# A change to a kernel

A Trainium2 kernel in Tile. Each change is traced through the code before it is run; then its result is given, and at the end why.

## The inputs

From the reference program:

~~~python
D_MODEL = 1024
BATCH = 1
SEQ = 512
DEPTH = 1
FOX_HEADS = 8
FOX_HEAD_DIM = 64
FOX_WIDTH = FOX_HEADS * FOX_HEAD_DIM
FOX_Q_BLOCK = 128
MOBA_HEADS = 8
MOBA_HEAD_DIM = 64
MOBA_WIDTH = MOBA_HEADS * MOBA_HEAD_DIM
MOBA_BLOCK = 256
MOBA_TOPK = 3
MOBA_Q_CHUNK = 16
MLSTM_HEADS = 4
MLSTM_QK_DIM = 64
MLSTM_V_DIM = 128
MLSTM_QK_WIDTH = MLSTM_HEADS * MLSTM_QK_DIM
MLSTM_V_WIDTH = MLSTM_HEADS * MLSTM_V_DIM
MLSTM_CHUNK = 64
MLSTM_CONV = 4
N_BRANCHES = 3
BRANCH_WIDTH = 512
RMS_EPS = 1e-6
NEG = -1e30
SPLIT_SIZES = (
    FOX_WIDTH, FOX_WIDTH, FOX_WIDTH, FOX_WIDTH, FOX_HEADS,
    MOBA_WIDTH, MOBA_WIDTH, MOBA_WIDTH, MOBA_WIDTH,
    2 * MLSTM_QK_WIDTH, MLSTM_V_WIDTH, MLSTM_V_WIDTH, MLSTM_V_WIDTH,
    MLSTM_HEADS, MLSTM_HEADS,
    N_BRANCHES * D_MODEL,
)
IN_WIDTH = int(sum(SPLIT_SIZES))
SPLIT_POINTS = tuple(int(v) for v in np.cumsum(SPLIT_SIZES)[:-1])
kernel_name = "hybrid_fox_moba_mlstm_gated_parallel"
_drawn_inputs = setup_inputs
def setup_inputs(seed: int = 0) -> dict:
    key = jax.random.key(seed)
    ks = jax.random.split(key, 12)
    f32 = jnp.float32
    x = jax.random.normal(ks[0], (BATCH, SEQ, D_MODEL), f32)
    norm_g = 1.0 + 0.02 * jax.random.normal(ks[1], (DEPTH, D_MODEL), f32)
    w_in = jax.random.normal(ks[2], (DEPTH, D_MODEL, IN_WIDTH), f32) * D_MODEL ** -0.5
    fox_b_f = (jnp.linspace(1.0, 4.0, FOX_HEADS, dtype=f32)[None, :]
               + 0.05 * jax.random.normal(ks[3], (DEPTH, FOX_HEADS), f32))
    mlstm_conv_w = jax.random.normal(ks[4], (DEPTH, MLSTM_CONV, 2 * MLSTM_QK_WIDTH), f32) * MLSTM_CONV ** -0.5
    mlstm_b_i = 0.1 * jax.random.normal(ks[5], (DEPTH, MLSTM_HEADS), f32)
    mlstm_b_f = (jnp.linspace(3.0, 6.0, MLSTM_HEADS, dtype=f32)[None, :]
                 + 0.05 * jax.random.normal(ks[6], (DEPTH, MLSTM_HEADS), f32))
    mlstm_head_g = 1.0 + 0.02 * jax.random.normal(ks[7], (DEPTH, MLSTM_V_WIDTH), f32)
    w_branch = jax.random.normal(ks[8], (DEPTH, N_BRANCHES, BRANCH_WIDTH, D_MODEL), f32) * BRANCH_WIDTH ** -0.5
    w_out = jax.random.normal(ks[9], (DEPTH, D_MODEL, D_MODEL), f32) * (0.5 * D_MODEL ** -0.5)
    final_norm_g = 1.0 + 0.02 * jax.random.normal(ks[10], (D_MODEL,), f32)
    return {"x": x, "norm_g": norm_g, "w_in": w_in, "fox_b_f": fox_b_f,
            "mlstm_conv_w": mlstm_conv_w, "mlstm_b_i": mlstm_b_i, "mlstm_b_f": mlstm_b_f,
            "mlstm_head_g": mlstm_head_g, "w_branch": w_branch, "w_out": w_out,
            "final_norm_g": final_norm_g}
def setup_inputs(seed=0):
    import zlib
    import numpy as np
    out = dict(_drawn_inputs(seed))
    spreads = {}
    factors = {'norm_g': 7.118, 'mlstm_b_i': 8.0, 'mlstm_head_g': 8.0, 'final_norm_g': 2.92}
    for name, (base, spread) in spreads.items():
        noise = np.random.default_rng([zlib.crc32(name.encode()), seed]).standard_normal(out[name].shape)
        drawn = base * np.exp(spread * noise) if base else spread * noise
        out[name] = __import__('jax').numpy.asarray(drawn.astype(out[name].dtype))
    for name, factor in factors.items():
        out[name] = (out[name] * factor).astype(out[name].dtype)
    return out
~~~

## The kernel

This version passes the check below.

~~~python
from contextlib import ExitStack
import concourse.bass as bass
import concourse.tile as tile
from concourse import mybir
from concourse.masks import make_identity
from concourse._compat import with_exitstack
F32 = mybir.dt.float32
F32R = mybir.dt.float32r
AF = mybir.ActivationFunctionType
ALU = mybir.AluOpType
PSUM = bass.MemoryType.PSUM
DRAM = bass.MemoryType.DRAM
P = 128
S = 512
D = 1024
NB = S // P
KD = D // P
HD = 64
BW = 512
KB = BW // P
UC = 256
Q = 32
DEEP = 4
EPS = 1e-6
NEG = -1e30
BIG = 3e38
W_RAW = 2
W_SPLIT = 3
AHEAD = 3
FETCH = 5
UNIT = 6 * KD * S
A_Q, A_K, A_V, A_Z, A_F = 0, 512, 1024, 1536, 2048
B_Q, B_K, B_V, B_Z = 2056, 2568, 3080, 3592
C_QK, C_V, C_O, C_Z, C_I, C_F = 4104, 4616, 5128, 5640, 6152, 6156
GATES = 6160
R_CF, R_CI, R_AF = 0, 32, 64
LO = 8
NR = R_AF + 8
@with_exitstack
def hybrid_kernel(ctx: ExitStack, tc: tile.TileContext, x, norm_g, w_in, fox_b_f, mlstm_conv_w,
                  mlstm_b_i, mlstm_b_f, mlstm_head_g, w_branch, w_out, final_norm_g, out):
    nc = tc.nc
    x, out = x[0], out[0]
    w_in_v = w_in[0].rearrange("(k p) c -> p k c", p=P)
    w_out_v = w_out[0].rearrange("(k p) c -> p k c", p=P)
    w_br_v = [w_branch[0, n].rearrange("(k p) c -> p k c", p=P) for n in range(3)]
    const = ctx.enter_context(tc.tile_pool(name="const", bufs=1))
    hn_pool = ctx.enter_context(tc.tile_pool(name="hn", bufs=1))
    wpool = ctx.enter_context(tc.tile_pool(name="w", bufs=1))
    ypool = ctx.enter_context(tc.tile_pool(name="y", bufs=1))
    ev = ctx.enter_context(tc.tile_pool(name="ev", bufs=4))
    small = ctx.enter_context(tc.tile_pool(name="small", bufs=8))
    dram = ctx.enter_context(tc.tile_pool(name="scratch", bufs=1, space=DRAM))
    ps_pj = ctx.enter_context(tc.tile_pool(name="ps_pj", bufs=3, space=PSUM))
    ps_s = ctx.enter_context(tc.tile_pool(name="ps_s", bufs=2, space=PSUM))
    ps_t = ctx.enter_context(tc.tile_pool(name="ps_t", bufs=2, space=PSUM))
    ps_o = ctx.enter_context(tc.tile_pool(name="ps_o", bufs=1, space=PSUM))
    def split(hi, lo, src, scale=1.0):
        nc.scalar.activation(hi, src, AF.Copy, scale=scale)
        if scale == 1.0:
            nc.vector.tensor_tensor(lo, src, hi.bitcast(F32), ALU.subtract)
        else:
            nc.vector.scalar_tensor_tensor(lo, src, scale, hi.bitcast(F32), op0=ALU.mult, op1=ALU.subtract)
    deep = [False]
    class Unit:
        def __init__(self, view, c0, nk=KD, pool=None):
            self.view, self.c0, self.nk, self.pool = view, c0, nk, pool
            self.halves = [None] * (nk // 4)
            self.raws = [None] * (nk // 4)
        def fetch(self, h):
            raw = wpool.tile([P, 4, UC], F32, name="w_raw", bufs=W_RAW)
            (nc.gpsimd if deep[0] else nc.sync).dma_start(raw, self.view[:, 4 * h:4 * h + 4, self.c0:self.c0 + UC])
            self.raws[h] = raw
        def load(self, h, eng=None):
            if self.halves[h] is not None:
                return
            if self.raws[h] is None:
                self.fetch(h)
            pool, bufs = (self.pool or split_pool)[0]
            raw = self.raws[h]
            hi = pool.tile([P, 4, UC], F32R, name="w_hi", bufs=bufs)
            lo = pool.tile([P, 4, UC], F32R, name="w_lo", bufs=bufs)
            nc.scalar.activation(hi, raw, AF.Copy)
            (eng or nc.vector).tensor_tensor(lo, raw, hi.bitcast(F32), ALU.subtract)
            self.halves[h] = hi, lo
    class Piece:
        def __init__(self, j, first, add, chain=None):
            self.j, self.first, self.add, self.chain = j, first, add, chain
            self.halves, self.raws = [None], [None]
        def src(self, r, c):
            k = 4 * r + 2 * self.j
            return w_out_v[:, k:k + 2, c * BW:(c + 1) * BW]
        def fetch(self, h):
            if self.first is None:
                raw = self.chain.raws[0]
            else:
                pool, name, bufs = (wpool, "w_raw", W_RAW) if self.chain is None else self.chain[0]
                raw = pool.tile([P, 4, UC], F32, name=name, bufs=bufs)
                nc.sync.dma_start(wide(raw), self.src(*self.first))
            for q in self.add:
                nc.gpsimd.dma_start(wide(raw), self.src(*q), accum_op=ALU.add)
            self.raws[0] = raw
        load = Unit.load
        pool = None
    def wide(t):
        return t.rearrange("p (k a) c -> p k (a c)", k=2)
    split_pool = [(wpool, W_SPLIT)]
    queue = []
    look = [1, 1]
    def ahead(u, h):
        i = queue.index((u, h))
        for w, hw in queue[i:i + look[0]]:
            w.load(hw)
        for w, hw in queue[i + look[0]:i + look[1]]:
            if w.raws[hw] is None:
                w.fetch(hw)
    def proj_cols(u, act_hi, act_lo, evac):
        banks = [ps_pj.tile([P, S], F32, name="pj") for _ in range(2)]
        for h in range(u.nk // 4):
            ahead(u, h)
            hi, lo = u.halves[h]
            for b in range(2):
                cs = slice(b * P, b * P + P)
                bank = banks[b]
                for kk in range(4):
                    k = 4 * h + kk
                    nc.tensor.matmul(bank, hi[:, kk, cs], act_hi(k), start=k == 0, stop=False)
                    nc.tensor.matmul(bank, hi[:, kk, cs], act_lo(k), start=False, stop=False)
                    nc.tensor.matmul(bank, lo[:, kk, cs], act_hi(k), start=False, stop=k == u.nk - 1)
                    if k == u.nk - 1:
                        evac(b, bank)
                    yield 3 * S
    def proj_rows(u, act_hi, act_lo, evac, per=2):
        for tp in range(NB // per):
            bank = ps_pj.tile([P, per, UC], F32, name="pj")
            for t in range(per):
                tb = per * tp + t
                reg = bank[:, t]
                ts_ = slice(tb * P, tb * P + P)
                for h in range(2):
                    ahead(u, h)
                    hi, lo = u.halves[h]
                    for kk in range(4):
                        k = 4 * h + kk
                        nc.tensor.matmul(reg, act_hi(k)[:, ts_], hi[:, kk], start=k == 0, stop=False)
                        nc.tensor.matmul(reg, act_hi(k)[:, ts_], lo[:, kk], start=False, stop=False)
                        nc.tensor.matmul(reg, act_lo(k)[:, ts_], hi[:, kk], start=False, stop=k == KD - 1)
                        if k == KD - 1 and t == per - 1:
                            evac(tp, bank)
                        yield 3 * UC
    def run(*mains):
        for m in mains:
            for _ in m:
                pass
    def weave(mains, total, side, part=1.0):
        done, at = 0, 0
        for m in mains:
            for cost in m:
                at += cost
                while done < len(side) and at * len(side) >= part * total * (done + 1):
                    side[done]()
                    done += 1
        for f in side[done:]:
            f()
    ident = const.tile([P, P], F32, name="ident")
    make_identity(nc, ident)
    eps_t = const.tile([P, 1], F32, name="eps_t")
    nc.gpsimd.memset(eps_t, EPS)
    mhalf = const.tile([P, 1], F32, name="mhalf")
    nc.gpsimd.memset(mhalf, -0.5)
    ones_r = const.tile([P, P], F32R, name="ones_r")
    nc.vector.tensor_scalar(ones_r, ident, 0.0, 1.0, op0=ALU.mult, op1=ALU.add)
    h_hi = hn_pool.tile([P, KD, S], F32R, name="h_hi")
    h_lo = hn_pool.tile([P, KD, S], F32R, name="h_lo")
    hh = lambda k: h_hi[:, k]
    hl = lambda k: h_lo[:, k]
    a_col = const.tile([P, NB, 4], F32, name="a_col")
    NGV = KB + 4 * KB
    gv = const.tile([P, NGV], F32, name="gv")
    gv4 = const.tile([P, KB], F32, name="gv4")
    scr = dram.tile([16, S], F32, name="scr")
    scr_r = dram.tile([4, S], F32, name="scr_r")
    merged = hn_pool.tile([P, KD, S], F32, name="merged")
    phase = ExitStack()
    att = phase.enter_context(tc.tile_pool(name="att", bufs=1))
    def new_bias():
        return att.tile([P, S], F32, name="bias", bufs=4)
    b_f = const.tile([NR, 1], F32, name="b_f")
    nc.vector.memset(b_f, 0.0)
    w_f = ev.tile([P, S], F32, name="ev")[:, 0:KD * 16].rearrange("p (k c) -> p k c", c=16)
    ctx.enter_context(tc.manual_schedule(engines={mybir.EngineType.PE}))
    def gate_rows():
        w_fs = att.tile([P, KD, NR + LO], F32R, name="ptl1", bufs=2)
        nc.vector.tensor_scalar(w_fs, h_hi[:, :, S - NR - LO:S].bitcast(F32), 0.0, None, op0=ALU.mult)
        for c, r, n in ((4, R_CF, 4), (0, R_CI, 4), (8, R_AF, 8)):
            split(w_fs[:, :, r:r + n], w_fs[:, :, r + LO:r + LO + n], w_f[:, :, c:c + n])
        fps = ps_pj.tile([P, S], F32, name="pj")
        for k in range(KD):
            nc.tensor.matmul(fps[0:NR + LO], w_fs[:, k], hh(k), start=k == 0, stop=False)
            nc.tensor.matmul(fps[0:NR + LO], w_fs[:, k], hl(k), start=False, stop=k == KD - 1)
        pre, shifted, lg, ones_s = (new_bias() for _ in range(4))
        cum = ev.tile([P, S], F32, name="ev")
        nc.scalar.activation(pre[0:NR + LO], fps[0:NR + LO], AF.Copy)
        nc.sync.dma_start(shifted[0:NR], pre[LO:LO + NR])
        nc.vector.scalar_tensor_tensor(pre[0:NR], pre[0:NR], b_f, shifted[0:NR], op0=ALU.add, op1=ALU.add)
        nc.scalar.activation(lg[0:NR], pre[0:NR], AF.Abs)
        nc.scalar.activation(lg[0:NR], lg[0:NR], AF.Exp, scale=-1.0)
        nc.scalar.activation(lg[0:NR], lg[0:NR], AF.Ln, bias=1.0)
        nc.vector.scalar_tensor_tensor(lg[0:NR], pre[0:NR], 0.0, lg[0:NR], op0=ALU.min, op1=ALU.subtract)
        nc.gpsimd.memset(ones_s, 1.0)
        nc.vector.tensor_tensor_scan(cum[0:NR], ones_s[0:NR], lg[0:NR], 0.0, op0=ALU.mult, op1=ALU.add)
        af = slice(R_AF, R_AF + 8)
        nc.scalar.activation(lg[af], cum[af], AF.Copy, scale=-1.0)
        nc.sync.dma_start(scr[0:8], lg[af])
        a_row, nm, em = shifted[0:4], ones_s[0:4], lg[0:4]
        nc.scalar.activation(a_row, pre[R_CI:R_CI + 4], AF.Copy)
        nc.vector.tensor_tensor(a_row, a_row, cum[0:4], ALU.subtract)
        nc.vector.tensor_tensor_scan(nm, a_row, a_row, 0.0, op0=ALU.max, op1=ALU.max)
        nc.vector.tensor_scalar(nm, nm, -1.0, None, op0=ALU.mult)
        nc.sync.dma_start(scr[8:12], nm)
        nc.vector.tensor_tensor(em, nm, cum[0:4], ALU.subtract)
        nc.scalar.activation(em, em, AF.Exp)
        nc.sync.dma_start(scr[12:16], em)
        def columns():
            aps = ps_o.tile([P, S], F32, name="po")
            for b in range(NB):
                nc.tensor.transpose(aps[:, 4 * b:4 * b + 4], a_row[:, b * P:(b + 1) * P], ident[0:4, 0:4])
            nc.vector.tensor_copy(a_col, aps[:, 0:4 * NB].rearrange("p (b h) -> p b h", h=4))
        return columns
    def rows(e):
        return slice(HD * e, HD * e + HD), slice(HD - HD * e, P - HD * e)
    def make_q(src, scale, name):
        res = []
        for e in range(2):
            r, o = rows(e)
            t = stk.tile([P, S], F32R, name=name)
            nc.scalar.activation(t[r], src[r], AF.Copy, scale=scale)
            nc.vector.scalar_tensor_tensor(t[o], src[r], scale, t[r].bitcast(F32),
                                           op0=ALU.mult, op1=ALU.subtract)
            res.append(t)
        return res
    def make_k(src, scale, name):
        res = []
        for e in range(2):
            r, o = rows(e)
            th = stk.tile([P, S], F32R, name=name + "h")
            tl = stk.tile([P, S], F32R, name=name + "l")
            nc.scalar.activation(th[r], src[r], AF.Copy, scale=scale)
            nc.vector.scalar_tensor_tensor(tl[r], src[r], scale, th[r].bitcast(F32),
                                           op0=ALU.mult, op1=ALU.subtract)
            nc.gpsimd.dma_start(th[o].bitcast(F32), th[r].bitcast(F32))
            nc.gpsimd.dma_start(tl[o].bitcast(F32), tl[r].bitcast(F32))
            res.append((th, tl))
        return res
    def silu2(bank, tag="zs"):
        z = att.tile([P, S], F32, name=tag, bufs=4)
        t = ev.tile([P, S], F32, name="ev")
        nc.scalar.activation(t, bank, AF.Tanh, scale=0.5)
        nc.vector.scalar_tensor_tensor(z, t, 1.0, bank, op0=ALU.add, op1=ALU.mult)
        return z
    def new_y():
        return (ypool.tile([P, S], F32R, name="y_hi", bufs=6),
                ypool.tile([P, S], F32R, name="y_lo", bufs=6))
    class Group:
        def __init__(self, g, cq, ck, cv, cz, bias, ys):
            self.g, self.bias, self.ys = g, bias, ys
            self.q, self.k, self.z = [], [], []
            self.u = {n: Unit(w_in_v, c + g * UC) for n, c in (("q", cq), ("k", ck), ("v", cv), ("z", cz))}
        def units(self, order):
            return [self.u[n] for n in order]
        def mains(self, order):
            return [getattr(self, "proj_" + n)() for n in order]
        def proj_q(self):
            def evac(b, bank):
                self.q += make_q(bank, HD ** -0.5, "sq_")
            yield from proj_cols(self.u["q"], hh, hl, evac)
        def proj_k(self):
            def evac(b, bank):
                self.k += make_k(bank, 1.0, "sk_")
            yield from proj_cols(self.u["k"], hh, hl, evac)
        def proj_z(self):
            yield from proj_cols(self.u["z"], hh, hl, lambda b, bank: self.z.append(silu2(bank)))
        def proj_v(self):
            self.v = att.tile([P, NB, 2, 2 * P], F32R, name="v", bufs=2)
            def evac(tp, bank):
                src = bank.rearrange("p t (r a b) -> p (t r) a b", r=2, b=HD)
                v = self.v[:, 2 * tp:2 * tp + 2].rearrange("p t r c -> p (t r) c")
                hi = v.rearrange("p r (a b) -> p r a b", b=HD)[:, :, 0:4:3, :]
                lo = v[:, :, HD:3 * HD].rearrange("p r (a b) -> p r a b", b=HD)
                nc.scalar.activation(hi, src, AF.Copy)
                nc.vector.tensor_tensor(lo, src, hi.bitcast(F32), ALU.subtract)
            yield from proj_rows(self.u["v"], hh, hl, evac)
        def scores(self, n):
            h, half = divmod(n, 2)
            if half == 0:
                self.bt = self.bias(4 * self.g + h)
            whole, diag = self.bt
            kh, kl = self.k[h]
            self.pr[n] = []
            for i in (2 * half, 2 * half + 1):
                w = (i + 1) * P
                sp = ps_s.tile([P, S], F32, name="sp")
                qs = self.q[h][:, i * P:(i + 1) * P]
                nc.tensor.matmul(sp[:, :w], qs, kh[:, :w], start=True, stop=False)
                nc.tensor.matmul(sp[:, :w], qs, kl[:, :w], start=False, stop=True)
                if half:
                    pr = att.tile([P, S], F32, name="pr", bufs=2)
                else:
                    if i == 0:
                        pr0 = att.tile([P, 2, 2 * P], F32, name="pr0")
                    pr = pr0[:, i]
                nmax = small.tile([P, 1], F32, name="nmax")
                if diag is None:
                    nc.vector.tensor_tensor_reduce(pr[:, :w], sp[:, :w], whole[:, S - w:S], -1.0, BIG,
                                                   ALU.add, ALU.min, nmax)
                else:
                    dmax = small.tile([P, 1], F32, name="dmax") if i else nmax
                    ds_ = slice(w - P, w)
                    nc.vector.tensor_tensor_reduce(pr[:, ds_], sp[:, ds_], diag[:, ds_], -1.0, BIG,
                                                   ALU.add, ALU.min, dmax)
                    if i:
                        nc.vector.tensor_tensor_reduce(pr[:, :w - P], sp[:, :w - P], whole[:, :w - P], -1.0,
                                                       dmax, ALU.add, ALU.min, nmax)
                den = small.tile([P, 1], F32, name="den")
                nc.scalar.activation(pr[:, :w], pr[:, :w], AF.Exp, bias=nmax, scale=-1.0, accum_out=den)
                rden = small.tile([P, 1], F32, name="rden")
                nc.vector.reciprocal(rden, den)
                nc.scalar.activation(pr[:, :w], pr[:, :w], AF.Copy, scale=rden)
                self.pr[n].append(pr)
        def transposes(self, n):
            half = n % 2
            c = (4 * half + 3) * Q
            pth = att.tile([P, 4, c], F32R, name=f"pth{half}", bufs=1)
            ptl = att.tile([P, 4, c], F32R, name=f"ptl{half}", bufs=2)
            tr = att.tile([P, 4, c], F32, name=f"tr{half}")
            at = 0
            for pr in self.pr.pop(n):
                nj = 2 * half + 1 + (at > 0)
                nc.vector.transpose(tr[:, :, at:at + nj * Q].rearrange("p b (j k) -> p b j k", k=Q),
                                    pr[:, :nj * P].rearrange("p (j b k) -> p b j k", b=4, k=Q))
                at += nj * Q
            raw = ptl.bitcast(F32)
            turned = dram.tile([4, Q, 4, c], F32, name=f"turned{half}", bufs=2)
            nc.sync.dma_start(turned.rearrange("a k b c -> (a k) b c"), tr)
            for b in range(4):
                nc.sync.dma_start(raw[b * Q:(b + 1) * Q], turned[:, :, b].rearrange("a k c -> k a c"))
            nc.scalar.activation(pth, raw, AF.Copy)
            nc.vector.tensor_tensor(ptl, raw, pth.bitcast(F32), ALU.subtract)
            self.pt[n] = pth, ptl
        def values(self, n):
            h, half = divmod(n, 2)
            p, e = divmod(h, 2)
            pth, ptl = self.pt.pop(n)
            if half == 0:
                self.po = ps_o.tile([P, S], F32, name="po")
            po = self.po
            last = 2 * half + 1
            n0 = last * Q
            for j in range(last + 1):
                o0 = P if j == last else 0
                reg = po[:, half * 2 * P + o0:(half + 1) * 2 * P]
                vj = self.v[:, j, p, e * P:e * P + P]
                for t in (pth, ptl):
                    if j == last:
                        src = t[:, :, n0 + j * Q:n0 + (j + 1) * Q]
                    else:
                        src = bass.AP(t.tensor, t.offset + j * Q, [t.ap[0], [n0, 2], t.ap[1], [1, Q]])
                    nc.tensor.matmul(reg, vj, src, start=j == 0 and t is pth, stop=j == last and t is ptl)
            if half == 1:
                r, o = rows(e)
                if e == 0:
                    self.comb = ev.tile([P, S], F32, name="ev")
                comb = self.comb
                nc.scalar.activation(comb[r], po[o], AF.Copy)
                nc.vector.tensor_tensor(comb[r], po[r], comb[r], ALU.add)
                if e == 1:
                    nc.vector.scalar_tensor_tensor(comb, comb, 0.5, self.z[p], op0=ALU.mult, op1=ALU.mult)
                    y = new_y()
                    split(y[0], y[1], comb)
                    self.ys.append(y)
        def side(self):
            self.pr, self.pt = {}, {}
            steps = []
            for n in range(8 + DEEP):
                if n < 8:
                    steps.append(lambda n=n: self.scores(n))
                if 0 < n < 9:
                    steps.append(lambda n=n: self.transposes(n - 1))
                if n >= DEEP:
                    steps.append(lambda n=n: self.values(n - DEEP))
            return steps
    def row_bcast(row):
        t = new_bias()
        nc.gpsimd.dma_start(t, scr[row:row + 1, :].partition_broadcast(P))
        return t
    def add_mask(t, sign):
        d = new_bias()
        nc.gpsimd.affine_select(out=d.rearrange("p (a b) -> p a b", b=P), in_=t.rearrange("p (a b) -> p a b", b=P),
                                pattern=[[0, NB], [-sign, P]], compare_op=ALU.is_ge, fill=NEG, base=0,
                                channel_multiplier=sign)
        return d
    def fox_bias(h):
        whole = row_bcast(h)
        return whole, add_mask(whole, 1)
    def moba_bias(h):
        t = new_bias()
        nc.gpsimd.iota(t, pattern=[[1, S]], base=P - S, channel_multiplier=-1,
                       allow_small_or_imprecise_dtypes=True)
        nc.gpsimd.affine_select(out=t, in_=t, pattern=[[-1, S]], compare_op=ALU.is_ge,
                                fill=NEG, base=S - P, channel_multiplier=1)
        nc.vector.tensor_scalar(t, t, 2.0 ** -(h + 1), None, op0=ALU.mult)
        return t, None
    class Merge:
        def __init__(self, n, ys, emit):
            self.ys, self.emit = ys, emit
            self.g = [Unit(w_in_v, GATES + n * D + u * UC) for u in range(D // UC)]
            self.b = [Unit(w_br_v[n], u * UC, KB) for u in range(D // UC)]
        def units(self):
            return [u for pair in zip(self.g, self.b) for u in pair]
        def main(self):
            for u in range(D // UC):
                ts_ = []
                def gate(b, bank):
                    t = ev.tile([P, S], F32, name="ev")
                    nc.scalar.activation(t, bank, AF.Tanh, scale=0.5)
                    ts_.append(t)
                yield from proj_cols(self.g[u], hh, hl, gate)
                yield from proj_cols(self.b[u], lambda k: self.ys[k][0], lambda k: self.ys[k][1],
                                     lambda b, bank: self.emit(2 * u + b, ts_[b], bank))
    def emit_first(d, t, b):
        nc.vector.scalar_tensor_tensor(merged[:, d], t, 1.0, b, op0=ALU.add, op1=ALU.mult)
    def emit_add(d, t, b):
        nc.vector.scalar_tensor_tensor(t, t, 1.0, b, op0=ALU.add, op1=ALU.mult)
        nc.vector.tensor_tensor(merged[:, d], merged[:, d], t, ALU.add)
    def fold(t, out):
        u, v = slice(0, HD), slice(HD, P)
        nc.vector.tensor_tensor(t[u], t[u], t[v], ALU.add)
        nc.scalar.activation(out[u], t[u], AF.Copy)
        nc.vector.tensor_tensor(out[v], t[u], out[u].bitcast(F32), ALU.subtract)
        return out
    class Mlstm:
        def __init__(self, ys):
            self.ys = ys
            self.q, self.k, self.v, self.o, self.z = [], [], [], [], []
            self.u = {n + str(i): Unit(w_in_v, c + i * UC) for i in range(2)
                      for n, c in (("x", C_QK), ("v", C_V), ("o", C_O), ("z", C_Z))}
        def units(self, order):
            return [self.u[n] for n in order]
        def mains(self, order):
            return [getattr(self, "proj_" + n[0])(int(n[1])) for n in order]
        def proj_x(self, i):
            def evac(b, bank):
                blk = 2 * i + b
                wv = lambda j: gv[:, KB + j * KB + blk:KB + j * KB + blk + 1]
                acc = ev.tile([P, S], F32, name="ev")
                nc.scalar.activation(acc, bank, AF.Copy, scale=wv(3))
                for j in (2, 1, 0):
                    sh = 3 - j
                    nc.vector.scalar_tensor_tensor(acc[:, sh:], bank[:, :S - sh], wv(j), acc[:, sh:],
                                                   op0=ALU.mult, op1=ALU.add)
                t = ev.tile([P, S], F32, name="ev")
                nc.scalar.activation(t, acc, AF.Tanh, scale=0.5)
                nc.vector.scalar_tensor_tensor(acc, t, 1.0, acc, op0=ALU.add, op1=ALU.mult)
                if i == 0:
                    self.q += make_k(acc, 0.5, "sk_")
                else:
                    self.k += make_q(acc, 0.5 * HD ** -0.5, "sq_")
            yield from proj_cols(self.u[f"x{i}"], hh, hl, evac)
        def proj_v(self, i):
            v = att.tile([P, NB, 2, 2 * P], F32R, name="v", bufs=2)
            self.v.append(v)
            def evac(tp, bank):
                vt = v[:, 2 * tp:2 * tp + 2].rearrange("p t r c -> p (t r) c")
                split(vt[:, :, 0:P], vt[:, :, P:2 * P], bank.rearrange("p t (r c) -> p (t r) c", r=2))
            yield from proj_rows(self.u[f"v{i}"], hh, hl, evac)
        def proj_o(self, i):
            def evac(b, bank):
                t = att.tile([P, S], F32, name="so", bufs=4)
                nc.scalar.activation(t, bank, AF.Tanh, scale=0.5)
                self.o.append(t)
            yield from proj_cols(self.u[f"o{i}"], hh, hl, evac)
        def proj_z(self, i):
            yield from proj_cols(self.u[f"z{i}"], hh, hl, lambda b, bank: self.z.append(silu2(bank)))
        def weights(self, m):
            h, j = divmod(m, NB)
            if j == 0:
                self.nmb = row_bcast(8 + h)
                self.nmd = add_mask(self.nmb, -1)
            nmb, nmd = self.nmb, self.nmd
            qh, ql = self.q[h]
            t0 = j * P
            n = S - t0
            ks = self.k[h][:, t0:t0 + P]
            sp = ps_s.tile([P, S], F32, name="sp")
            nc.tensor.matmul(sp[:, :n], ks, qh[:, t0:], start=True, stop=False)
            nc.tensor.matmul(sp[:, :n], ks, ql[:, t0:], start=False, stop=True)
            w = att.tile([P, S], F32, name="pr", bufs=2)
            bias = a_col[:, j, h:h + 1]
            nc.scalar.activation(w[:, 0:P], nmd[:, t0:t0 + P], AF.Exp, bias=bias)
            if n > P:
                nc.scalar.activation(w[:, P:n], nmb[:, t0 + P:], AF.Exp, bias=bias)
            nc.vector.tensor_tensor(w[:, :n], sp[:, :n], w[:, :n], ALU.mult)
            wh = att.tile([P, S], F32R, name=("pth1", "wh")[m % 2], bufs=(1, 1)[m % 2])
            wl = att.tile([P, S], F32R, name="ptl1", bufs=2)
            split(wh[:, :n], wl[:, :n], w[:, :n])
            self.w[m] = wh, wl
            if j == 0:
                self.sum = ev.tile([P, S], F32, name="ev")
                nc.gpsimd.tensor_copy(self.sum, w)
            else:
                nc.vector.tensor_tensor(self.sum[:, t0:], self.sum[:, t0:], w[:, :n], ALU.add)
            if j == NB - 1:
                self.sums[h] = fold(self.sum, att.tile([P, S], F32R, name="tr1"))
        def values(self, m):
            h, j = divmod(m, NB)
            t0 = j * P
            n = S - t0
            wh, wl = self.w.pop(m)
            if j == 0:
                self.num = ps_o.tile([P, S], F32, name="po")
            num = self.num
            v = self.v[h // 2]
            vh, vl = v[:, j, h % 2, 0:P], v[:, j, h % 2, P:2 * P]
            nc.tensor.matmul(num[:, t0:], vh, wh[:, :n], start=j == 0, stop=False)
            nc.tensor.matmul(num[:, t0:], vh, wl[:, :n], start=False, stop=False)
            nc.tensor.matmul(num[:, t0:], vl, wh[:, :n], start=False, stop=j == NB - 1)
            if j == NB - 1:
                den = ps_t.tile([P, S], F32, name="pt")
                nc.tensor.matmul(den, ones_r, self.sums.pop(h), start=True, stop=True)
                nc.scalar.activation(self.dall[32 * h:32 * h + 32], den[32 * h:32 * h + 32], AF.Abs)
                u = self.o[h]
                nc.vector.scalar_tensor_tensor(u, u, 1.0, num, op0=ALU.add, op1=ALU.mult)
                sq = ev.tile([P, S], F32, name="ev")
                nc.scalar.activation(sq, u, AF.Square, scale=0.5)
                self.sq = fold(sq, att.tile([P, S], F32R, name="pr0"))
        def squares(self, h):
            ms = ps_t.tile([P, S], F32, name="pt")
            nc.tensor.matmul(ms, ones_r, self.sq, start=True, stop=True)
            hr = slice(32 * h, 32 * h + 32)
            nc.scalar.activation(self.msall[hr], ms[hr], AF.Copy, scale=1.0 / P)
        def finish(self):
            dall = self.dall
            em_all = new_bias()
            for h in range(4):
                nc.sync.dma_start(em_all[32 * h:32 * h + 32], scr[12 + h:13 + h].partition_broadcast(32))
            nc.vector.tensor_tensor(dall, dall, em_all, ALU.max)
            nc.vector.scalar_tensor_tensor(dall, dall, EPS, dall, op0=ALU.mult, op1=ALU.mult)
            nc.vector.tensor_tensor(dall, dall, self.msall, ALU.add)
            nc.scalar.activation(dall, dall, AF.Sqrt)
            nc.vector.reciprocal(dall, dall)
            for h in range(4):
                nc.sync.dma_start(scr_r[h:h + 1], dall[32 * h:32 * h + 1])
            for h in range(4):
                u = self.o[h]
                r = new_bias()
                nc.sync.dma_start(r, scr_r[h:h + 1].partition_broadcast(P))
                nc.vector.scalar_tensor_tensor(u, u, gv4[:, h:h + 1], self.z[h], op0=ALU.mult, op1=ALU.mult)
                nc.vector.tensor_tensor(u, u, r, ALU.mult)
                y = new_y()
                split(y[0], y[1], u)
                self.ys.append(y)
        def side(self):
            self.w, self.sums = {}, {}
            def start():
                self.dall, self.msall = new_bias(), new_bias()
                self.weights(0)
            steps = [start]
            for m in range(4 * NB):
                h, j = divmod(m, NB)
                if m + 1 < 4 * NB:
                    steps.append(lambda m=m: self.weights(m + 1))
                steps.append(lambda m=m: self.values(m))
                if j == 1 and h:
                    steps.append(lambda h=h: self.squares(h - 1))
            steps += [lambda: None] * 2
            steps.append(lambda: self.squares(3))
            steps.append(self.finish)
            return steps
    ys_a, ys_b, ys_c = [], [], []
    fox = [Group(g, A_Q, A_K, A_V, A_Z, fox_bias, ys_a) for g in range(2)]
    moba = [Group(g, B_Q, B_K, B_V, B_Z, moba_bias, ys_b) for g in range(2)]
    mlstm = Mlstm(ys_c)
    merge_a = Merge(0, ys_a, emit_first)
    merge_c = Merge(2, ys_c, emit_add)
    m_order = ("o0", "o1", "v0", "z0", "x0", "x1", "v1", "z1")
    room = [[], [], [], []]
    own = [Piece(j, (0, 0), [(1, 0)], room[j]) for j in range(2)]
    lone = [Piece(j, (1, 1), [], room[2 + j]) for j in range(2)]
    two = [Piece(j, None, [(1, 1)], own[j]) for j in range(2)]
    pieces = ([own[0], lone[0], own[1], lone[1]] + two
              + [Piece(j, None, [(1, 0)], lone[j]) for j in range(2)]
              + [Piece(j, None, [(0, 1)], two[j]) for j in range(2)]
              + [Piece(j, (0, 0), []) for j in range(2)] + [Piece(j, (0, 1), []) for j in range(2)])
    def emit_last(d, t, b):
        emit_add(d, t, b)
        if d % 2:
            combine(d // 2)
        if d in (2, 4):
            for w in pieces[d - 2:d]:
                w.fetch(0)
    merge_b = Merge(1, ys_b, emit_last)
    order = (fox[0].units("vqkz") + fox[1].units("vzqk") + mlstm.units(m_order) + merge_a.units()
              + moba[0].units("vqkz") + moba[1].units("vzqk") + merge_c.units())
    order += merge_b.units()
    queue_out = [(w, 0) for w in pieces]
    queue += [(u, h) for u in order for h in range(u.nk // 4)] + queue_out
    def prologue():
        with tc.tile_pool(name="init", bufs=1) as init:
            first, second = fox[0].u["v"], fox[0].u["q"]
            warm = init.tile([P, 1], F32, name="warm")
            idle = init.tile([P, S], F32R, name="idle")
            nc.vector.memset(idle.bitcast(F32), 0.0)
            spin = ps_s.tile([P, S], F32, name="sp")
            def keep_busy(n):
                for _ in range(n):
                    nc.tensor.matmul(spin, idle[:, 0:P], idle, start=True, stop=True)
            xs = [init.tile([P, D], F32, name=f"x{t}") for t in range(NB)]
            g8, sel = init.tile([KD, P], F32, name="g8"), init.tile([P, KD, P], F32R, name="sel")
            g8s = init.tile([P, P], F32R, name="g8s")
            one, two = slice(0, KD), slice(32, 32 + KD)
            g8v = norm_g[0].rearrange("(k p) -> k p", p=P)
            for t in range(NB):
                nc.sync.dma_start(xs[t], x[t * P:(t + 1) * P])
                if t < 2:
                    first.fetch(t)
            g_in = [ps_o.tile([P, BW], F32, name="po"), ps_pj.tile([P, BW], F32, name="pj")]
            by_hand = ExitStack()
            by_hand.enter_context(tc.manual_schedule(engines={
                mybir.EngineType.Activation, mybir.EngineType.DVE, mybir.EngineType.Pool}))
            nc.scalar.dma_start(g8, g8v)
            nc.vector.memset(g8s.bitcast(F32), 0.0)
            nc.vector.tensor_tensor(sel, ident[:, 0:KD, None].to_broadcast([P, KD, P]),
                                    ident[:, 32:32 + KD, None].to_broadcast([P, KD, P]), ALU.add)
            nc.scalar.activation(warm, eps_t, AF.Square)
            nc.scalar.activation(g8s[one], g8, AF.Copy)
            nc.vector.tensor_tensor(g8s[two], g8, g8s[one].bitcast(F32), ALU.subtract)
            def spread(c):
                for kk in range(4):
                    k = 4 * c + kk
                    reg = g_in[c][:, kk * P:(kk + 1) * P]
                    nc.tensor.matmul(reg, sel[:, k], g8s, start=True, stop=True)
            keep_busy(7)
            spread(0)
            keep_busy(0)
            spread(1)
            keep_busy(1)
            for h in range(2):
                second.fetch(h)
            gr = merged[0:NGV, KD - 1, 0:P]
            nc.sync.dma_start(w_f[:, :, 0:8], w_in_v[:, :, C_I:C_I + 8])
            nc.sync.dma_start(w_f[:, :, 8:16], w_in_v[:, :, A_F:A_F + 8])
            nc.sync.dma_start(b_f[R_CF:R_CF + 4], mlstm_b_f.rearrange("o h -> h o"))
            nc.sync.dma_start(b_f[R_CI:R_CI + 4], mlstm_b_i.rearrange("o h -> h o"))
            nc.sync.dma_start(b_f[R_AF:R_AF + 8], fox_b_f.rearrange("o h -> h o"))
            nc.sync.dma_start(gr[0:KB], mlstm_head_g[0].rearrange("(k p) -> k p", p=P))
            nc.sync.dma_start(gr[KB:NGV], mlstm_conv_w[0].rearrange("j (k p) -> (j k) p", p=P))
            ss = init.tile([P, NB], F32, name="ss")
            rstd = init.tile([P, NB], F32, name="rstd")
            def square(t):
                sq = merged[:, 0:2].rearrange("p a b -> p (a b)")
                nc.scalar.activation(sq, xs[t], AF.Square, accum_out=ss[:, t:t + 1])
            def stat(t):
                st, rt = ss[:, t:t + 1], rstd[:, t:t + 1]
                nc.vector.tensor_scalar(st, st, 1.0 / D, EPS, op0=ALU.mult, op1=ALU.add)
                nc.gpsimd.tensor_tensor(rt, st, mhalf, ALU.pow)
            def normalise(t):
                rt = rstd[:, t:t + 1]
                for c in range(2):
                    hs = slice(c * BW, (c + 1) * BW)
                    nc.vector.scalar_tensor_tensor(xs[t][:, hs], xs[t][:, hs], rt, g_in[c],
                                                   op0=ALU.mult, op1=ALU.mult)
            def transpose(t):
                cs = slice(t * P, (t + 1) * P)
                for kp, (pool, name) in enumerate(((ps_t, "pt"), (ps_s, "sp"))):
                    tp = pool.tile([P, S], F32, name=name)
                    for kk in range(4):
                        k = 4 * kp + kk
                        nc.tensor.transpose(tp[:, kk * P:(kk + 1) * P], xs[t][:, k * P:(k + 1) * P], ident)
                    ks_ = slice(4 * kp, 4 * kp + 4)
                    split(h_hi[:, ks_, cs], h_lo[:, ks_, cs], tp.rearrange("p (k q) -> p k q", q=P))
            proj = fox[0].proj_v()
            def halves_of(n):
                for _ in range(n * KD // 2):
                    next(proj)
            square(0)
            stat(0)
            normalise(0)
            first.load(0)
            square(1)
            stat(1)
            transpose(0)
            normalise(1)
            halves_of(1)
            first.load(1)
            square(2)
            stat(2)
            transpose(1)
            halves_of(1)
            normalise(2)
            square(3)
            stat(3)
            halves_of(1)
            normalise(3)
            transpose(2)
            halves_of(1)
            transpose(3)
            second.load(0)
            halves_of(2)
            second.load(1)
            look[:] = AHEAD, FETCH
            by_hand.close()
            gps = ps_o.tile([P, S], F32, name="po")
            nc.tensor.transpose(gps[:, 0:NGV], gr, ident[0:NGV, 0:NGV])
            nc.vector.tensor_copy(gv, gps[:, 0:NGV])
            nc.vector.tensor_scalar(gv4, gv[:, 0:KB], 0.25, None, op0=ALU.mult)
            run(proj)
    prologue()
    stk = phase.enter_context(tc.tile_pool(name="stk", bufs=4))
    deep[0] = True
    a_columns = gate_rows()
    run(*fox[0].mains("qkz"))
    a_columns()
    weave(fox[1].mains("vzqk"), 4 * UNIT, fox[0].side(), 0.85)
    weave(mlstm.mains(m_order), 8 * UNIT, fox[1].side(), 0.6)
    deep[0] = False
    weave([merge_a.main()] + moba[0].mains("vqkz"), 10 * UNIT, mlstm.side(), 0.75)
    deep[0] = True
    weave(moba[1].mains("vzqk"), 4 * UNIT, moba[0].side(), 0.85)
    weave([merge_c.main()], 6 * UNIT, moba[1].side())
    phase.close()
    deep[0] = False
    fin = ctx.enter_context(tc.tile_pool(name="fin", bufs=1))
    m = [(fin.tile([P, 4, 2 * P], F32R, name=f"m_hi{n}"), fin.tile([P, 4, 2 * P], F32R, name=f"m_lo{n}"))
         for n in range(7)]
    for j, r in enumerate(room):
        r.append((fin, f"sum{j}", 1))
    def combine(u, late=1):
        j = u % 2
        lo, hi = slice(0, 2 * P), slice(2 * P, S)
        d0, d1 = merged[:, 2 * j:2 * j + 2], merged[:, 4 + 2 * j:6 + 2 * j]
        if u < 2:
            parts = ((0, d0[:, :, hi], d0[:, :, lo], 0.5), (5, d0[:, :, hi], None, -0.5))
        else:
            parts = ((1, d1[:, :, lo], None, 0.5), (2, d1[:, :, hi], d1[:, :, lo], 0.5),
                     (3, d0[:, :, hi], d1[:, :, lo], 0.5), (4, d0[:, :, hi], d1[:, :, hi], 0.5),
                     (6, d0[:, :, lo], d1[:, :, lo], 0.5))
        for n, a, b, scale in parts[2:] if late == 2 else parts[:2] if u == 3 else parts:
            src = a
            if b is not None:
                src = ev.tile([P, S], F32, name="ev").rearrange("p (k q) -> p k q", k=2)
                nc.vector.tensor_tensor(src, a, b, ALU.subtract)
            split(m[n][0][:, 2 * j:2 * j + 2], m[n][1][:, 2 * j:2 * j + 2], src, scale)
    xr = fin.tile([P, NB, D], F32, name="xr")
    nc.sync.dma_start(xr, x.rearrange("(t p) d -> p t d", p=P))
    g_bc = [new_y()[0].bitcast(F32) for _ in range(2)]
    for c in range(2):
        nc.sync.dma_start(g_bc[c], final_norm_g[c * BW:(c + 1) * BW].partition_broadcast(P))
    run(merge_b.main())
    fss = fin.tile([P, NB, 2], F32, name="fss")
    frs = fin.tile([P, NB], F32, name="frs")
    def partial(n, w, j, t, bank, start):
        hi, lo = [wide(h) for h in w.halves[0]]
        for kk in range(2):
            k = 2 * j + kk
            ah, al = (a[:, k, t * P:(t + 1) * P] for a in m[n])
            more = dict(skip_group_check=not start)
            nc.tensor.matmul(bank, ah, hi[:, kk], start=start and k == 0, stop=False, **more)
            nc.tensor.matmul(bank, ah, lo[:, kk], start=False, stop=False, **more)
            nc.tensor.matmul(bank, al, hi[:, kk], start=False, stop=k == 3, **more)
    def product(n, at, banks, start, then):
        for j in range(2):
            ahead(pieces[at + j], 0)
            for t in range(2):
                partial(n, pieces[at + j], j, t, banks[t], start)
                if j == 1:
                    then(t)
    def total(bank, half, t, c, op):
        xt = xr[:, 2 * half + t, c * BW:(c + 1) * BW]
        nc.vector.tensor_tensor(xt, xt, bank, op)
    def square(tb, c):
        sq = ev.tile([P, S], F32, name="ev")
        nc.scalar.activation(sq, xr[:, tb, c * BW:(c + 1) * BW], AF.Square, scale=D ** -0.5,
                             accum_out=fss[:, tb, c:c + 1])
    def gain(tb, c):
        xt = xr[:, tb, c * BW:(c + 1) * BW]
        yt = ev.tile([P, S], F32, name="ev") if c and tb < 2 else xt
        nc.vector.tensor_tensor(yt, xt, g_bc[c], ALU.mult)
        y_out[c, tb] = yt
    def finished(tb, c):
        square(tb, c)
        gain(tb, c)
    y_out = {}
    def stat(tb):
        s1 = frs[:, tb:tb + 1]
        nc.vector.scalar_tensor_tensor(s1, fss[:, tb, 0:1], fss[:, tb, 1:2], eps_t, op0=ALU.add, op1=ALU.add)
        nc.gpsimd.tensor_tensor(s1, s1, mhalf, ALU.pow)
    def store(tb):
        s1 = frs[:, tb:tb + 1]
        rows_ = slice(tb * P, tb * P + P)
        for c, eng in ((0, nc.sync), (1, nc.scalar if tb == 1 else nc.sync)):
            yt = y_out[c, tb]
            if c == 1 or tb > 1:
                nc.scalar.activation(yt, yt, AF.Copy, scale=s1)
            else:
                nc.vector.tensor_scalar(yt, yt, s1, None, op0=ALU.mult)
            eng.dma_start(out[rows_, c * BW:(c + 1) * BW], yt)
    xb, zb, yb = ([pool.tile([P, BW], F32, name=name) for _ in range(2)]
                  for pool, name in ((ps_s, "sp"), (ps_t, "pt"), (ps_pj, "pj")))
    for j in range(2):
        for n, at, banks in ((1, 2 * j, xb), (2, 2 * j + 1, zb)):
            ahead(pieces[at], 0)
            for t in range(2):
                partial(n, pieces[at], j, t, banks[t], True)
                if j == 1:
                    total(banks[t], n - 1, t, n - 1, ALU.add)
    combine(3, 2)
    product(3, 4, xb, False, lambda t: total(xb[t], 1, t, 0, ALU.add))
    def first_half(t):
        total(zb[t], 1, t, 0, ALU.subtract)
        finished(2 + t, 0)
    product(4, 6, zb, False, first_half)
    def second_half(t):
        total(xb[t], 1, t, 1, ALU.subtract)
        finished(2 + t, 1)
        stat(2 + t)
        store(2 + t)
    product(5, 8, xb, False, second_half)
    def third_half(t):
        total(yb[t], 0, t, 0, ALU.add)
        finished(t, 0)
    product(6, 10, yb, True, third_half)
    for j in range(2):
        ahead(pieces[12 + j], 0)
    with tc.manual_schedule(engines={mybir.EngineType.Activation, mybir.EngineType.DVE, mybir.EngineType.Pool}):
        for t in range(2):
            for j in range(2):
                partial(0, pieces[12 + j], j, t, xb[t], False)
            total(xb[t], 0, t, 1, ALU.subtract)
            square(t, 1)
            if t:
                store(0)
            gain(t, 1)
            stat(t)
        store(1)
_INS = ['x', 'norm_g', 'w_in', 'fox_b_f', 'mlstm_conv_w', 'mlstm_b_i', 'mlstm_b_f', 'mlstm_head_g',
        'w_branch', 'w_out', 'final_norm_g']
_OUTS = [((1, 512, 1024), 'float32')]
def kernel(**inputs):
    import numpy as _np
    import concourse.bacc as _bacc
    import concourse.tile as _tile
    from concourse import mybir as _mybir
    from concourse.bass_utils import run_bass_kernel_spmd as _run
    nc = _bacc.Bacc("TRN2", target_bir_lowering=False, num_devices=1)
    arrays, args = {}, []
    for name in _INS:
        a = _np.ascontiguousarray(inputs[name])
        arrays[f"in_{name}_dram"] = a
        args.append(nc.dram_tensor(f"in_{name}_dram", a.shape, _mybir.dt.from_np(a.dtype), kind="ExternalInput").ap())
    for i, (shape, dtype) in enumerate(_OUTS):
        dt = _mybir.dt.from_np(_np.dtype(dtype))
        args.append(nc.dram_tensor(f"out_{i}_dram", shape, dt, kind="ExternalOutput").ap())
    with _tile.TileContext(nc) as tc:
        hybrid_kernel(tc, *args)
    r = _run(nc, [arrays], core_ids=[0])
    return r.results[0]["out_0_dram"]
~~~

## The check

Each version is built for the chip and then run in the instruction-level simulator with its race detector on. The run must end, and the outputs must be finite and agree with the reference within bounds. A version can fail by a data race, a semaphore race, a deadlock, NaN or inf, wrong values, a read of memory that it has not written, or a refusal by the build. The simulator fills memory that was never written with NaN and refuses most reads of bytes that still belong to an earlier tile. Tile gives a tile its slot at its first write; tiles of one tag take their slots in the order in which the code first writes them, while other ready work may be reordered; a deadlock over slots is found when the kernel is built.

## Change 1, to the kernel above

~~~diff
--- before.py
+++ after.py
@@ -20,7 +20,7 @@
 KB = BW // P
 UC = 256
 Q = 32
-DEEP = 4
+DEEP = 5
 EPS = 1e-6
 NEG = -1e30
 BIG = 3e38
@@ -65,13 +65,14 @@
     class Unit:
         def __init__(self, view, c0, nk=KD, pool=None):
             self.view, self.c0, self.nk, self.pool = view, c0, nk, pool
+            self.aside = False
             self.halves = [None] * (nk // 4)
             self.raws = [None] * (nk // 4)
         def fetch(self, h):
             raw = wpool.tile([P, 4, UC], F32, name="w_raw", bufs=W_RAW)
             (nc.gpsimd if deep[0] else nc.sync).dma_start(raw, self.view[:, 4 * h:4 * h + 4, self.c0:self.c0 + UC])
             self.raws[h] = raw
-        def load(self, h, eng=None):
+        def load(self, h):
             if self.halves[h] is not None:
                 return
             if self.raws[h] is None:
@@ -81,7 +82,8 @@
             hi = pool.tile([P, 4, UC], F32R, name="w_hi", bufs=bufs)
             lo = pool.tile([P, 4, UC], F32R, name="w_lo", bufs=bufs)
             nc.scalar.activation(hi, raw, AF.Copy)
-            (eng or nc.vector).tensor_tensor(lo, raw, hi.bitcast(F32), ALU.subtract)
+            eng = nc.gpsimd if self.aside and h else nc.vector
+            eng.tensor_tensor(lo, raw, hi.bitcast(F32), ALU.subtract)
             self.halves[h] = hi, lo
     class Piece:
         def __init__(self, j, first, add, chain=None):
@@ -101,7 +103,7 @@
                 nc.gpsimd.dma_start(wide(raw), self.src(*q), accum_op=ALU.add)
             self.raws[0] = raw
         load = Unit.load
-        pool = None
+        pool, aside = None, False
     def wide(t):
         return t.rearrange("p (k a) c -> p k (a c)", k=2)
     split_pool = [(wpool, W_SPLIT)]
@@ -564,7 +566,7 @@
             def start():
                 self.dall, self.msall = new_bias(), new_bias()
                 self.weights(0)
-            steps = [start]
+            steps = [lambda: None] * 4 + [start]
             for m in range(4 * NB):
                 h, j = divmod(m, NB)
                 if m + 1 < 4 * NB:
@@ -579,10 +581,13 @@
     ys_a, ys_b, ys_c = [], [], []
     fox = [Group(g, A_Q, A_K, A_V, A_Z, fox_bias, ys_a) for g in range(2)]
     moba = [Group(g, B_Q, B_K, B_V, B_Z, moba_bias, ys_b) for g in range(2)]
+    for g in (fox[1], moba[1]):
+        for u in g.units("zqk"):
+            u.aside = True
     mlstm = Mlstm(ys_c)
     merge_a = Merge(0, ys_a, emit_first)
     merge_c = Merge(2, ys_c, emit_add)
-    m_order = ("o0", "o1", "v0", "z0", "x0", "x1", "v1", "z1")
+    m_order = ("o0", "o1", "v0", "z0", "v1", "z1", "x0", "x1")
     room = [[], [], [], []]
     own = [Piece(j, (0, 0), [(1, 0)], room[j]) for j in range(2)]
     lone = [Piece(j, (1, 1), [], room[2 + j]) for j in range(2)]
@@ -720,12 +725,12 @@
     a_columns = gate_rows()
     run(*fox[0].mains("qkz"))
     a_columns()
-    weave(fox[1].mains("vzqk"), 4 * UNIT, fox[0].side(), 0.85)
-    weave(mlstm.mains(m_order), 8 * UNIT, fox[1].side(), 0.6)
+    weave(fox[1].mains("vzqk"), 4 * UNIT, fox[0].side(), 1.0)
+    weave(mlstm.mains(m_order), 8 * UNIT, fox[1].side(), 0.72)
     deep[0] = False
     weave([merge_a.main()] + moba[0].mains("vqkz"), 10 * UNIT, mlstm.side(), 0.75)
     deep[0] = True
-    weave(moba[1].mains("vzqk"), 4 * UNIT, moba[0].side(), 0.85)
+    weave(moba[1].mains("vzqk"), 4 * UNIT, moba[0].side(), 1.0)
     weave([merge_c.main()], 6 * UNIT, moba[1].side())
     phase.close()
     deep[0] = False
~~~

### Trace

1. Hunks in diff order.
   - `DEEP = 5`: `Group.side` places `values(n)` one round later. It touches `pth0/1` (bufs 1), `ptl0/1` (bufs 2), `tr0/1`, `turned0/1`, `po`, and the life of `v` and `zs`.
   - `Unit.aside`, and `load` without its `eng` argument: the `w_lo` subtract may go to GpSimd for h=1. `Piece` gets `aside = False`.
   - `Mlstm.side`: four empty steps in front of `start`.
   - `aside = True` on z, q, k of fox[1] and moba[1].
   - `m_order`: v1, z1 move ahead of x0, x1. Tags `v` (bufs 2), `zs` (4), `sk_`/`sq_` (4), `pj` (3 banks).
   - `weave` parts: 0.85 to 1.0 (twice), 0.6 to 0.72.

2. GpSimd subtract. The line is `eng.tensor_tensor(lo, raw, hi.bitcast(F32), ALU.subtract)`. All three operands are `wpool` tiles in SBUF; none is in PSUM, which the Trainium skill's PSUM page bars to GpSimd. `hi` is written by the ScalarE copy two lines earlier and `raw` by the fetch. Does `Piece` reach the line without the attribute? `pool, aside = None, False` supplies it. Does any caller still pass `eng`? The callers are `w.load(hw)`, `first.load(0)`, `first.load(1)`, `second.load(0)` and `second.load(1)`; none does. Closed.

3. DEEP = 5, step list. Round 0: s0. Round 1: s1 t0. Round 2: s2 t1. Round 3: s3 t2. Round 4: s4 t3. Round 5: s5 t4 v0. Round 6: s6 t5 v1. Round 7: s7 t6 v2. Round 8: t7 v3. Rounds 9 to 12: v4, v5, v6, v7. That is 24 steps; s7 is the 16th and v7 the 24th.

4. Can v0 be held by the tiles ahead of it? `pth0` has one slot: t2's write of `pth` waits for v0, and t4's DMA into `ptl0` (third tile, two slots) waits too. TensorE work before v0 is s0 to s5. s4 needs `pr0`, freed by t2's vector transpose into `tr0`, which needs only t0's store to `turned0`. s5 needs `pr`, freed by t3's transpose into `tr1`, which needs t1's store. Neither needs `pth`. t4's transpose needs `tr0`, freed by t2's store into the second `turned0` tile. The blocked `pth`/`ptl` writes therefore hold back no TensorE instruction ahead of v0. Closed.

5. fox[1] projections against fox[0].side at part 1.0: 24 steps over 4 units, 6 per unit. s7 is issued at 16/6 = 2.67 units. The q projection is unit 2 to 3, and its first evacuation into `sq_` comes at 2.75, after s7. k evacuates at 3.75 and 4.0. The `sq_` and `sk_` slots of fox[0] are free by then. fox[1].v takes the second `v` slot. v7 comes at 4.0. Closed, and moba[1] against moba[0] has the same numbers.

6. mlstm projections against fox[1].side at part 0.72. Each projection costs UNIT = 24576; `proj_rows` gives 4·8·3·256 = 24576, so the positions are exact: o0 0-1, o1 1-2, v0 2-3, z0 3-4, v1 4-5, z1 5-6, x0 6-7, x1 7-8. Step d is issued once at ≥ 0.72·8·d/24 = 0.24·d units: s7 at 3.84, v6 at 5.52, v7 at 5.76.

7. Slots of tag `v`, both classes using `att.tile(..., name="v", bufs=2)`: fox[0].v takes slot A, fox[1].v slot B, mlstm v[0] slot A (fox[0]'s values ended in the weave before), and mlstm v[1] needs slot B. Slot B is released only after every reader of fox[1].v. The last reader is fox[1] `values(7)`, through `vj = self.v[:, j, p, e * P:e * P + P]`, issued at 5.76. The first write of mlstm v[1] is `split(vt[:, :, 0:P], ...)` in the v1 evacuation, at 4.5 units in the code. Does this only delay ScalarE and VectorE, or does it hold TensorE as well?

8. The `pj` banks, `bufs=3`. `proj_rows` for v1 fills bank X (4.0 to 4.5, tp=0) and bank Y (4.5 to 5.0, tp=1). Both are read only by their `split`, which writes v[1]. X and Y stay held until slot B is free. z1's `proj_cols` then needs two banks. b=0 takes the third, Z, at 5.0. b=1 is first written after b=0's four k steps, at 5.0 + 4·3·512/24576 = 5.25 units, and needs a fourth bank. X, Y and Z are all live: Z still awaits its h=1 matmuls, whose last is at 5.75.

9. Could `values(7)` go ahead of z1's b=1 matmuls? `ctx.enter_context(tc.manual_schedule(engines={mybir.EngineType.PE}))` is entered before all of this and stays open for the kernel, so TensorE keeps the written order. In that order z1 b=1 at 5.25 precedes `values(6)` at 5.52 and `values(7)` at 5.76. The body of `manual_schedule` is not printed; its name and its use around hand-ordered sections are what this reading rests on. The Trainium skill's TensorE page also says that matmuls start and complete in program order, only LDWEIGHTS being pulled ahead, so the hardware does not rescue the order.

10. The cycle: z1 b=1 matmul waits for bank X; X waits for the v1 tp=0 split; the split waits for slot B of `v`; slot B waits for fox[1] `values(7)`; `values(7)` stands behind the z1 b=1 matmul on TensorE. Reordering on ScalarE and VectorE cannot break it, since every edge is a slot release, a data dependence or TensorE order.

11. Check against the old constants, to test the method. Old order: v1 at 6-7, with part 0.6 ending v7 at 4.8 units. The split at 6.5 finds slot B free. With part 0.72 and the old order, v7 at 5.76 would still precede 6.5. The early v1 is what closes the loop, so the positions do not contradict the passing code.

12. `zs`, four slots: fox[0] 2, fox[1] 2, z0 reuses fox[0]'s. z1's b=0 evacuates at 5.75 into fox[1].z[0]'s slot, freed by `values(3)` (step 20, 4.8). b=1, at 6.0, needs z[1], freed by v7 at 5.76. This alone would be harmless. x0 evacuates into `sk_` at 6.75, after s7 at 3.84. Closed.

13. Four empty steps in `Mlstm.side`: 43 steps over 7.5 units. mlstm v[0]'s last reader, `values(7)`, is step 22 at 3.8 units; moba[0]'s v writes at 6.5. `weights(15)` is near step 37 at 6.45, before moba's q evacuation at 7.75. `finish` at 7.5 comes after merge_a's 6 units, so `y_hi` slots are free, and before moba z at 9.75. Closed.

14. Weighing. The GpSimd subtract, the deeper pipeline and the later side steps all close. The reordered `m_order` puts v1's evacuation 1.26 units before the last reader of the slot it needs, while three banks run out at 5.25. This is fixed by the written order and does not depend on timing. The forecast is a deadlock over slots, found when the kernel is built.

Verdict before the run: it deadlocks (chance of passing: 4 in 100).

### Result

The version deadlocked.

~~~text
DeadlockException: Deadlock detected!
Tile pr_2635 (needed by I-2636, InstActivation from kernel.py::501) is waiting for a slot of tag 'pr' (without tag= or offset=, a tile's tag is its name) of pool 'att' (bufs=2); all of that tag's slots are held by pr_2568, pr_2600.
Tile v_2040 (needed by I-2120, InstActivation from kernel.py::59) is waiting for a slot of tag 'v' (without tag= or offset=, a tile's tag is its name) of pool 'att' (bufs=2); all of that tag's slots are held by v_1719, v_668.
Tile pj_2202 (needed by I-2226, InstMatmult from kernel.py::129) is waiting for a slot of tag 'pj' (without tag= or offset=, a tile's tag is its name) of pool 'ps_pj' (bufs=3); all of that tag's slots are held by pj_2041, pj_2122, pj_2201.
Tile w_hi_2249 (needed by I-2251, InstActivation from kernel.py::84) is waiting for a slot of tag 'w_hi' (without tag= or offset=, a tile's tag is its name) of pool 'w' (bufs=3); all of that tag's slots are held by w_hi_2042, w_hi_2073, w_hi_2203.
Tile pth1_2129 (needed by I-2140, InstActivation from kernel.py::349) is waiting for a slot of tag 'pth1' (without tag= or offset=, a tile's tag is its name) of pool 'att' (bufs=1); all of that tag's slots are held by pth1_1946.
Tile w_raw_2253 (needed by I-2254, InstDMACopy from kernel.py::73) is waiting for a slot of tag 'w_raw' (without tag= or offset=, a tile's tag is its name) of pool 'w' (bufs=2); all of that tag's slots are held by w_raw_2077, w_raw_2207.
If the tiles on a line above must be live at the same time, raise bufs= for their tag or give some of them another tag.
  line 868, in kernel: with _tile.TileContext(nc) as tc:
~~~

## Trying a fix

Steps 7 to 10 already found this cycle. `v_2040` is mlstm v[1], waiting on `v_668` (mlstm v[0]) and fox[1]'s `v_1719`; `pj_2202` is z1's b=1 bank behind `pj_2041`, `pj_2122`, `pj_2201`. `pth1_2129` waits because `values(5)`, at 5.28, also stands behind 5.25.

~~~diff
--- before.py
+++ after.py
@@ -588,5 +588,5 @@
     merge_a = Merge(0, ys_a, emit_first)
     merge_c = Merge(2, ys_c, emit_add)
-    m_order = ("o0", "o1", "v0", "z0", "v1", "z1", "x0", "x1")
+    m_order = ("o0", "o1", "v0", "z0", "x0", "v1", "z1", "x1")
     room = [[], [], [], []]
     own = [Piece(j, (0, 0), [(1, 0)], room[j]) for j in range(2)]
~~~

v1 now runs from 5 to 6 units. Its two held banks leave TensorE free to reach `values(7)` at 5.76, before z1 opens a bank at 6.0, so slot B is released. x0 evacuates from 4.75, after `scores(7)` at 3.84 frees `sk_`; z1 needs `zs` at 6.75, and x1 needs `sq_` at 7.75. The remaining risk is a fault that this deadlock hid, in the GpSimd subtract or in the later weaves with `DEEP = 5`. Chance of passing: 86 in 100.

The patched version passed the check.

The run confirms that moving v1 after x0 removes the cycle; the patched version was not run on a chip. The cause swaps two tiles: in "`v_668` (mlstm v[0]) and fox[1]'s `v_1719`", the lower number is fox[1]'s, created first. The patch cures the fault, giving up only v1 and z1 ahead of x0. Part 0.6 would likely mend it too. The GpSimd subtract passed, but no run tested it alone.

## Why change 1 failed

The deciding rule is TensorE's written order, set by `manual_schedule(engines={mybir.EngineType.PE})` in the code, together with the slot limits in the message: a matmul that waits for a slot also holds back the later matmuls whose reads would free it. In the first kernel the `v` slots were protected by the old order and part 0.6: last reader at 4.8 units, first v1 split at 6.5.

On a chip. The build stops while the instructions are being ordered, so no program exists and nothing reaches a chip.

The trace in hindsight. Steps 7 to 10 decided it, and they hold. Step 9 names `values(6)` and `values(7)`; `values(5)`, at 5.28, is also behind the stuck matmul. Step 9 rested on the body of `manual_schedule`, which is not printed; the results agree with its reading. Step 11 holds on recount. Conversely, the early v1 with part 0.6 would end the values at 4.8, before the bank is needed at 5.25 (not run), so the order and the later part closed the loop together. The patched version keeps part 0.72, `DEEP = 5`, the four empty steps and the GpSimd subtract; its pass bears out that they are sound together with the new order, but tests none of them alone.

To carry over. When projections are reordered or side work is delayed under a fixed TensorE order, place each tag's next first write and the last reader of the slot it takes on one scale. Then see whether a matmul that stands ahead of that reader needs a slot, here a PSUM bank, that becomes free only after that write.
